# A change to a kernel

A Trainium2 kernel in raw Bass. Each change is traced through the code before it is run; then its result is given, and at the end why.

## The inputs

From the reference program:

~~~python
D_MODEL = 1024
BATCH = 1
SEQ = 256
DEPTH = 1
SSD_WIDTH = D_MODEL
ATTN_WIDTH = D_MODEL
MIX_WIDTH = SSD_WIDTH + ATTN_WIDTH
SSD_HEAD_DIM = 64
SSD_HEADS = SSD_WIDTH // SSD_HEAD_DIM
SSD_GROUPS = 2
SSD_HEADS_PER_GROUP = SSD_HEADS // SSD_GROUPS
SSD_STATE = 128
SSD_CONV = 4
SSD_CHUNK = 128
SSD_CONV_DIM = SSD_WIDTH + 2 * SSD_GROUPS * SSD_STATE
ATTN_HEAD_DIM = 64
ATTN_HEADS = ATTN_WIDTH // ATTN_HEAD_DIM
KV_HEADS = 4
Q_PER_KV = ATTN_HEADS // KV_HEADS
KV_WIDTH = KV_HEADS * ATTN_HEAD_DIM
CMP_BLOCK = 32
CMP_STRIDE = 16
CMP_HIDDEN = 256
SLC_BLOCK = 64
SLC_TOPK = 16
WINDOW = 512
Q_BLOCK = 64
ROPE_THETA = 10000.0
N_GATES = 3
PEER_HEADS = 8
PEER_KEYS = 128
PEER_EXPERTS = PEER_KEYS * PEER_KEYS
PEER_KEY_DIM = 256
PEER_TOPK = 16
PEER_TOKEN_BLOCK = 128
DN_ALPHA = (2 * DEPTH) ** 0.25
DN_BETA = (8 * DEPTH) ** -0.25
LN_EPS = 1e-5
RMS_EPS = 1e-5
NEG_INF = -1e30
BIG = 1e30
IN_PROJ_DIM = sum(SPLIT_SIZES)
kernel_name = "hymba_ssd_nsa_peer_deepnorm"
~~~

The reference program's inputs, by name, type and shape:

~~~text
x: float32 [1, 256, 1024]
w_in: float32 [1, 1024, 5184]
conv_w: float32 [1, 4, 1536]
conv_b: float32 [1, 1536]
dt_bias: float32 [1, 16]
a_log: float32 [1, 16]
d_skip: float32 [1, 16]
ssd_norm_w: float32 [1, 1024]
cmp_pos_k: float32 [1, 32, 64]
cmp_w1_k: float32 [1, 2048, 256]
cmp_w2_k: float32 [1, 256, 64]
cmp_pos_v: float32 [1, 32, 64]
cmp_w1_v: float32 [1, 2048, 256]
cmp_w2_v: float32 [1, 256, 64]
attn_norm_w: float32 [1, 1024]
w_out: float32 [1, 2048, 1024]
ln1_g: float32 [1, 1024]
ln1_b: float32 [1, 1024]
peer_w_query: float32 [1, 1024, 2048]
peer_sub_keys: float32 [1, 8, 2, 128, 128]
peer_u: float32 [1, 16384, 1024]
peer_v: float32 [1, 16384, 1024]
ln2_g: float32 [1, 1024]
ln2_b: float32 [1, 1024]
~~~

## The kernel

This version passes the check below. Parts that the changes do not touch are left out, as marked.

~~~python
import math
from contextlib import ExitStack
import numpy as np
import concourse.bass as bass
from concourse import mybir
P = 128
D = 1024
T = 256
NT = T // P
KD = D // P
NH = 16
HD = 64
NG = 2
NKV = 4
GQ = NH // NKV
CONV_C = 1536
NCONV = CONV_C // P
TAPS = 4
NCMP = 15
CSTRIDE = 16
CLEN = 32
CHID = 256
SLOT = 32
PH = 8
NKEY = 128
TOPK = 16
NEXP = NKEY * NKEY
ALPHA = 2 ** 0.25
EPS = 1e-5
NEG = -1e30
BELOW = -3e38
Z0, XBC0, DT0, Q0, KC0, KS0, G0 = 0, 1024, 2560, 2576, 3600, 4112, 5136
W_IN = 5184
TM_PIECES = [(DT0, 347), (DT0 + 347, 347), (DT0 + 694, 346), (KS0, 358), (KS0 + 358, 357), (KS0 + 715, 357)]
TM_W = sum(n for _, n in TM_PIECES)
TM_Q = Q0 - DT0
TM_KV = KC0 - DT0
TM_G = TM_KV + G0 - KS0
C_ID, C_TRI, C_STRICT, C_MASK = 0, 128, 256, 384
C_ROPE = 512
C_CROPE = C_ROPE + NT * 4 * HD
C_CBIAS = C_CROPE + 2 * HD
C_CVALID = C_CBIAS + NT * NCMP
C_IOTA = C_CVALID + NT * NCMP
C_HEAD = C_IOTA + TOPK
C_ALL = C_HEAD + GQ
WSLOTS = 2
WPIECE = 4096
RING = 8
RING0 = 6
ORDER1 = [6, 7, 2, 3, 4, 5, 0, 1]
STEPS = PH * TOPK
PARTS = 13
PART_EVERY = 8
AHEAD = [3, 1]
S_BANKS = [[0, 1, 2, 5], [0, 1]]
GATE_AT = [0, 5]
TAIL_BANKS = [2, 5]
LAG = 1
DIAGS = 4
TAIL_AT = [[part] for part in range(PARTS)] + [[]] * 3
CHOICE_AT = [[]] * PARTS + [[0, 1], [2, 3], [4, 5, 6]]
CHOOSE_AT = 1
CHOOSE_STEPS = [5, 5, 3, 3, 3, 2, 2]
def constants():
    c = np.zeros((P, C_ALL), np.float32)
    p, f = np.arange(P)[:, None], np.arange(P)[None, :]
    c[:, C_ID:C_ID + P] = p == f
    c[:, C_TRI:C_TRI + P] = p <= f
    c[:, C_STRICT:C_STRICT + P] = p > f
    c[:, C_MASK:C_MASK + P] = np.where(f <= p, 0, NEG)
    inv = np.float32(10000.0) ** (-np.arange(0, HD, 2, dtype=np.float32) / HD)
    def table(pos):
        a = pos.astype(np.float32)[:, None] * inv[None, :]
        cos, sin = np.cos(a), np.sin(a)
        return np.concatenate([cos, cos], 1), np.concatenate([-sin, sin], 1)
    for i in range(NT):
        cos, sin = table(np.arange(P) + i * P)
        at = C_ROPE + i * 4 * HD
        for j, v in enumerate((cos * HD ** -0.5, sin * HD ** -0.5, cos, sin)):
            c[:, at + j * HD:at + (j + 1) * HD] = v
        end = np.arange(NCMP) * CSTRIDE + CLEN - 1
        ok = end[None, :] <= (np.arange(P) + i * P)[:, None]
        c[:, C_CBIAS + i * NCMP:C_CBIAS + (i + 1) * NCMP] = np.where(ok, 0, NEG)
        c[:, C_CVALID + i * NCMP:C_CVALID + (i + 1) * NCMP] = ok
    cos, sin = table(np.arange(NCMP) * CSTRIDE + CLEN - 1)
    c[:NCMP, C_CROPE:C_CROPE + HD] = cos
    c[:NCMP, C_CROPE + HD:C_CROPE + 2 * HD] = sin
    c[:, C_IOTA:C_IOTA + TOPK] = np.arange(TOPK)[None, :]
    c[:, C_HEAD:C_HEAD + GQ] = (np.arange(P)[:, None] // SLOT) == np.arange(GQ)[None, :]
    return c
def units():
    return [(kv, gp, b) for kv in range(NKV) for gp in range(GQ // 2) for b in range(2)]
def bank_plan():
    jobs, turn = {}, [0] * 8
    def add(bank, *name):
        jobs[name] = (bank, turn[bank])
        turn[bank] += 1
    k = 0
    def rotate(*name):
        nonlocal k
        add(k % 6, *name)
        k += 1
    for c in range(NCONV):
        rotate("xbc", c)
    for c in range(4):
        rotate("cmp", c)
# ... lines 108 to 120 left out
    for i in range(NT):
        for half in range(2):
            rotate("xT", i, half)
    rotate("BT")
    rotate("acs")
# ... lines 126 to 154 left out
def layer(nc, x, xT, w_in, conv, prm, normw, posT, w1, w2, w_out, ln, wq, skT, uv, const, out):
    fp = mybir.dt.float32
    u32 = mybir.dt.uint32
    ALU = mybir.AluOpType
    ACT = mybir.ActivationFunctionType
    AX = mybir.AxisListType.X
    J = bank_plan()
    UN = units()
    ctx = ExitStack()
    with ctx:
        def sb(name, shape, dt=fp):
            return ctx.enter_context(nc.sbuf_tensor(name, shape, dt))
        def sem(name):
            return ctx.enter_context(nc.semaphore(name))
# ... lines 169 to 176 left out
        s_all = sb("s_all", [P, (NT * PH + 1) * 2 * NKEY])
# ... lines 178 to 197 left out
        tmp = sb("tmp", [P, 7664])
        def view(at, *shape, src=None, parts=P):
            size = math.prod(shape)
            v = (tmp if src is None else src)[0:parts, at:at + size]
            if len(shape) == 1:
                return v
            names = "abcd"[:len(shape)]
            kw = {n: s for n, s in zip(names[1:], shape[1:])}
            return v.rearrange(f"p ({' '.join(names)}) -> p {' '.join(names)}", **kw)
# ... lines 207 to 212 left out
        tm = view(at_x + (2 * NT + 2) * D, NT, TM_W, src=late)
        xT_sb = view(0, KD, T)
        xbcT = view(2048, NCONV, T + TAPS - 1)
        kd = view(2048 + NCONV * (T + TAPS - 1), 2, NKV, T)
# ... lines 217 to 224 left out
        E = view(2048, NH, P)
# ... lines 226 to 241 left out
        hTails = [view(2 * KD * P, KD, P, src=late), view(6144, KD, P)]
        qtoks = [view(at_x, 2 * PH * NKEY, src=late), view(0, 2 * PH * NKEY)]
        qpTs = [view(at_x + NT * D, 2 * PH, P, src=late), view(2048, 2 * PH, P)]
        r1s = [view(at_x + 2 * NT * D, D, src=late), view(4096, D)]
        junks = [view(at_x, D, src=late), view(5120, D)]
        at_tm = at_x + (2 * NT + 2) * D
# ... lines 248 to 267 left out
        diag = view(kv_place[1] + 256, DIAGS, P, src=late)
        acc2 = view(4096, D)
        outb = [view(5120, D), view(6144, D)]
        topi = sb("topi", [P, 2, TOPK], u32)
        gpos = sb("gpos", [P, 3, TOPK], u32)
        eidx = sb("eidx", [P, 2, TOPK], u32)
        ps = ctx.enter_context(nc.psum_tensor("ps", [P, 8, 512], fp))
        ident = cst[:, C_ID:C_ID + P]
        tri = cst[:, C_TRI:C_TRI + P]
        strict = cst[:, C_STRICT:C_STRICT + P]
        cmask = cst[:, C_MASK:C_MASK + P]
        full = [sem(f"bank{b}_full") for b in range(8)]
        free = [sem(f"bank{b}_free") for b in range(8)]
        w_here = [sem(f"w_here{s}") for s in range(WSLOTS)]
        c_here = sem("c_here")
        x_here = sem("x_here")
        xT_here = sem("xT_here")
        prm_here = sem("prm_here")
        sk_here = sem("sk_here")
        ln_here = sem("ln_here")
        dve_step = sem("dve_step")
        act_step = sem("act_step")
        pool_step = sem("pool_step")
        wout_used = sem("wout_used")
        pads_zero = sem("pads_zero")
        conv_done = sem("conv_done")
        silu_done = sem("silu_done")
# ... lines 295 to 326 left out
        ks_ready = sem("ks_ready")
        ks_used = sem("ks_used")
# ... lines 329 to 339 left out
        def row(slot):
            src, n = ((late, slot), (ring2, slot - 4), (wring, slot - 6))[(slot >= 4) + (slot >= 6)]
            return src[:, n * 2 * D:(n + 1) * 2 * D]
        def place(i, k):
            return k % RING0 if i == 0 else ORDER1[k % RING]
        def arrivals(i, pair, k):
            if i == 0:
                return (pair * 2 * TOPK + k) // RING0 + 1
            before = len(range(place(1, k), STEPS, RING0)) if place(1, k) < RING0 else 0
            return pair * (2 * TOPK // RING) + (before + k // RING + 1)
        def await_full(eng, *name):
            b, n = J[name]
            eng.wait_ge(full[b], n + 1)
            return ps[:, b, :]
        def await_free(eng, *name):
            b, n = J[name]
            if n:
                eng.wait_ge(free[b], n)
            return ps[:, b, :]
        def await_taken(eng, *name):
            b, n = J[name]
            eng.wait_ge(free[b], n + 1)
        def taken(ins, *name):
            ins.then_inc(free[J[name][0]], 1)
        def filled(ins, *name):
            ins.then_inc(full[J[name][0]], 1)
        def await_alone(eng, passed, what, value):
            eng.wait_ge(what, value)
            if not isinstance(value, int):
                eng.sem_inc(passed, 1)
        def bc(ap, axis, n):
            ap = ap.unsqueeze(axis)
            shape = list(ap.shape)
            shape[axis] = n
            return ap.to_broadcast(shape)
        def add_position(eng, w):
            half = CSTRIDE // 2
            for kv in range(NKV):
                for m in range(2):
                    pairs = kd[:, w, kv, m * CSTRIDE:(m + NCMP) * CSTRIDE].rearrange("p (n c j) -> p j c n", c=half, j=2)[:, 0, :, :]
                    rows = slice(m * half, (m + 1) * half)
                    last = eng.tensor_tensor(Xc[:, w, rows, kv * NCMP:(kv + 1) * NCMP], pairs, bc(pos[:, w, rows], 2, NCMP), ALU.add)
            return last
        pieces = []
        for n in range(3):
            pieces.append((w_in[:, XBC0 + 512 * n:XBC0 + 512 * (n + 1)], 512, ("xbc", 4 * n + 3)))
        pieces.append((w_in[:, KC0:KS0], 512, ("cmp", 3)))
        for n, (at, w) in enumerate(TM_PIECES):
            pieces.append((w_in[:, at:at + w], w, ("tm", n, NT - 1)))
        for n in range(2):
            pieces.append((w_in[:, Z0 + 512 * n:Z0 + 512 * (n + 1)], 512, ("z", n, NT - 1)))
        for w in range(2):
            pieces.append((w1[w], CHID, ("hid", w)))
        for i in range(NT):
            for n in range(4):
                pieces.append((w_out[512 * n:512 * (n + 1), :], D, 3 * i + n + 1 if n < 3 else ("mix", i, 1)))
            for n in range(4):
                pieces.append((wq[:, 512 * n:512 * (n + 1)], 512, ("q", i, n)))
        piece_no = iter(range(len(pieces)))
        def piece_view(k):
            src, n, _ = pieces[k]
            rows = src.shape[0] // P
            at = (k % WSLOTS) * WPIECE
            return wring[:, at:at + rows * n].rearrange("p (k n) -> p k n", k=rows)
        block = ctx.enter_context(nc.Block())
        @block.sync
        def _(sp):
            sp.dma_start(xT_sb, xT.rearrange("(k p) t -> p k t", p=P)).then_inc(xT_here, 16)
            for k, (src, n, _) in enumerate(pieces):
                if k == 2:
                    sp.dma_start(cst[:, :], const).then_inc(c_here, 16)
                    sp.dma_start(cw[:, :, :], conv).then_inc(prm_here, 16)
                    sp.dma_start(pr[:, :, :].rearrange("p a n -> p (a n)"), prm.to_broadcast([P, 3 * NH])).then_inc(prm_here, 16)
                    sp.dma_start(nw[:, :], normw).then_inc(prm_here, 16)
                    sp.dma_start(pos[:, :, :], posT).then_inc(prm_here, 16)
                    sp.dma_start(w2s[:, :, :, :].rearrange("p w c n -> p (w c) n"), w2.rearrange("w (c p) n -> p (w c) n", p=P)).then_inc(prm_here, 16)
                if k == 12:
                    sp.dma_start(x_sb[:, :, :], x.rearrange("(i p) n -> p i n", p=P)).then_inc(x_here, 16)
                    sp.dma_start(sk[:, :, :], skT).then_inc(sk_here, 16)
                    for j in range(4):
                        sp.dma_start(lnw[:, j, :], ln[j:j + 1, :].to_broadcast([P, D])).then_inc(ln_here, 16)
                if k >= WSLOTS:
                    end = pieces[k - WSLOTS][2]
                    if isinstance(end, int):
                        sp.wait_ge(wout_used, end)
                    else:
                        await_full(sp, *end)
                sp.dma_start(piece_view(k), src.rearrange("(k p) n -> p k n", p=P)).then_inc(w_here[k % WSLOTS], 16)
            for i in range(NT):
                sp.wait_ge(out_ready, i + 1)
                sp.dma_start(out[i * P:(i + 1) * P, :], outb[i]).then_inc(out_done, 16)
            sp.wait_ge(out_done, 16 * NT)
        @block.tensor
        def _(pe):
            mm = nc.tensor.matmul
            tr = nc.tensor.transpose
            def next_piece():
                k = next(piece_no)
                pe.wait_ge(w_here[k % WSLOTS], 16 * (k // WSLOTS + 1))
                return piece_view(k)
            pe.wait_ge(xT_here, 16)
            for kind, count in (("xbc", NCONV), ("cmp", 4)):
                for c in range(count):
                    if c % 4 == 0:
                        w = next_piece()
                    o = await_free(pe, kind, c)
                    for k in range(KD):
                        last = mm(o[:, 0:T], w[:, k, (c % 4) * P:(c % 4 + 1) * P], xT_sb[:, k, :], start=k == 0, stop=k == KD - 1)
                    filled(last, kind, c)
            for kind, widths in (("tm", [n for _, n in TM_PIECES]), ("z", [512, 512])):
                for n, width in enumerate(widths):
                    w = next_piece()
                    for i in range(NT):
                        o = await_free(pe, kind, n, i)
                        for k in range(KD):
                            last = mm(o[:, 0:width], xT_sb[:, k, i * P:(i + 1) * P], w[:, k, :], start=k == 0, stop=k == KD - 1)
                        filled(last, kind, n, i)
            pe.wait_ge(c_here, 16)
            for w in range(2):
# ... lines 459 to 489 left out
            for i in range(NT):
                for half in range(2):
                    o = await_free(pe, "xT", i, half)
                    for c in range(4):
                        last = tr(o[:, c * P:(c + 1) * P], xc[:, 4 * half + c, i * P:(i + 1) * P], ident)
                    filled(last, "xT", i, half)
            o = await_free(pe, "BT")
            for g in range(NG):
# ... lines 498 to 501 left out
            for i in range(NT):
                for n, m in enumerate((tri, strict)):
                    at = (2 * i + n) * NH
                    last = mm(o[:, at:at + NH], m, a_sb[:, i, :], start=True, stop=True)
            filled(last, "acs")
            for i in range(NT):
# ... lines 508 to 525 left out
                if i == 0:
                    pe.wait_ge(xdd_ready, 1)
                    await_taken(pe, "BT")
                    for g in range(NG):
                        o = await_free(pe, "st", g)
                        filled(mm(o, B_tm[:, g, :], xdd[:, g * 512:(g + 1) * 512], start=True, stop=True), "st", g)
                else:
                    for g in range(NG):
                        await_taken(pe, "st", g)
# ... lines 535 to 537 left out
            def tail(i, part):
                if part == 0:
                    pe.wait_ge(ymix_ready, i + 1)
                    for n in range(4):
                        o = await_free(pe, "mT", i, n)
                        for c in range(4):
                            last = tr(o[:, c * P:(c + 1) * P], ymixes[i][:, (4 * n + c) * P:(4 * n + c + 1) * P], ident)
                        filled(last, "mT", i, n)
                elif part <= 4:
                    n = part - 1
                    if n == 0:
                        mix[:] = [await_free(pe, "mix", i, half) for half in range(2)]
                    w = next_piece()
                    await_taken(pe, "mT", i, n)
                    for c in range(4):
                        for half in range(2):
                            last = mm(mix[half], mixTs[i][:, 4 * n + c, :], w[:, c, half * 512:(half + 1) * 512], start=n + c == 0, stop=n + c == 6)
                            if n + c == 6:
                                filled(last, "mix", i, half)
                    if n < 3:
                        last.then_inc(wout_used, 1)
                elif part == 6:
                    pe.wait_ge(h_ready, i + 1)
                    for n in range(2):
                        o = await_free(pe, "hT", i, n)
                        for c in range(4):
                            last = tr(o[:, c * P:(c + 1) * P], h_sb[:, i, (4 * n + c) * P:(4 * n + c + 1) * P], ident)
                        filled(last, "hT", i, n)
                elif 7 <= part <= 10:
                    n = part - 7
                    if n == 0:
                        for half in range(2):
                            await_taken(pe, "hT", i, half)
                    w = next_piece()
                    o = await_free(pe, "q", i, n)
                    for k in range(KD):
                        last = mm(o, hTails[i][:, k, :], w[:, k, :], start=k == 0, stop=k == KD - 1)
                    filled(last, "q", i, n)
                elif part == 11:
                    for n in range(4):
                        await_taken(pe, "q", i, n)
                        o = await_free(pe, "qpT", i, n)
                        for c in range(4):
                            last = tr(o[:, c * P:(c + 1) * P], qtoks[i][:, (4 * n + c) * P:(4 * n + c + 1) * P], ident)
                        filled(last, "qpT", i, n)
                elif part == 12:
                    pe.wait_ge(sk_here, 16)
                    for n in range(4):
                        await_taken(pe, "qpT", i, n)
                        o = await_free(pe, "s", i, n)
                        for c in range(4):
                            last = mm(o[:, c * NKEY:(c + 1) * NKEY], qpTs[i][:, 4 * n + c, :], sk[:, 4 * n + c, :], start=True, stop=True)
                        filled(last, "s", i, n)
            for i in range(NT):
                pe.wait_ge(qr_ready, i + 1)
                for n in range(4):
                    o = await_free(pe, "qT", i, n)
                    for g in range(4):
                        last = tr(o[0:HD, g * P:(g + 1) * P], qrs[i][:, 4 * n + g, :], ident)
                    filled(last, "qT", i, n)
                for b in range(2):
                    pe.wait_ge(kr_ready, 2 * i + b + 1)
                    o = await_free(pe, "kT", i, b)
                    src = kr if b == 0 else kr2
                    for kv in range(NKV):
                        last = tr(o[0:HD, kv * P:(kv + 1) * P], src[:, kv, :], ident)
# ... lines 604 to 614 left out
                def scores(u):
                    kv, gp, b = UN[u]
                    o = await_free(pe, "S", i, u)
                    for e in range(2):
                        h = kv * GQ + 2 * gp + e
                        n = (i + 1) * P
                        mm(o[:, e * T:e * T + n], qT[:, h, :], kT[:, b, kv, 0:n], start=True, stop=False, skip_group_check=True)
                        last = mm(o[:, e * T + i * P:e * T + n], ident, cmask, start=False, stop=True, skip_group_check=True)
                    filled(last, "S", i, u)
                def values(u):
                    kv, gp, b = UN[u]
                    await_taken(pe, "PT", i, u)
                    for e in range(2):
                        h = kv * GQ + 2 * gp + e
                        o = ps[:, 6 + h // 8, (h % 8) * HD:(h % 8 + 1) * HD]
                        for j in range(i + 1):
                            v = tm[:, j, TM_KV + 256 + 512 * b + kv * HD:TM_KV + 256 + 512 * b + (kv + 1) * HD]
                            last = mm(o, PTs[:, u % 2, e, j, :], v, start=False, stop=b == 1 and j == i, skip_group_check=True)
                    last.then_inc(pv_done, 1)
                if i:
                    pe.wait_ge(o_taken, 2 * i)
                else:
                    await_taken(pe, "vc")
                ahead = AHEAD[i]
# ... lines 639 to 665 left out
            def weighted(i, pair, k, o):
                pe.wait_ge(diag_ready, pair * (2 * TOPK) + (STEPS * i + k + 1))
                v_row = row(place(i, pair * 2 * TOPK + k if i == 0 else k))[:, D:2 * D]
                for n in range(2):
                    last = mm(o[n], diag[:, k % DIAGS, :], v_row[:, n * 512:(n + 1) * 512], start=False, stop=False, skip_group_check=True)
                last.then_inc(row_used, 1)
# ... lines 672 to 690 left out
        def _(act):
            steps = [0]
            def f(out, in_, func, **kw):
                return nc.scalar.activation(out, in_, func, **kw)
            def link(ins):
                steps[0] += 1
                ins.then_inc(act_step, 1)
                act.wait_ge(act_step, steps[0])
            act.wait_ge(pads_zero, 1)
            for c in range(NCONV):
                o = await_full(act, "xbc", c)
                taken(f(xbcT[:, c, TAPS - 1:], o[:, 0:T], ACT.Copy), "xbc", c)
            for c in range(4):
# ... lines 704 to 709 left out
                taken(last, "cmp", c)
            at = 0
            for n, (_, width) in enumerate(TM_PIECES):
                for i in range(NT):
                    o = await_full(act, "tm", n, i)
                    taken(f(tm[:, i, at:at + width], o[:, 0:width], ACT.Copy), "tm", n, i)
                at += width
            for n in range(2):
                for i in range(NT):
# ... lines 719 to 735 left out
            for i in range(NT):
                for half in range(2):
                    o = await_full(act, "xT", i, half)
                    taken(f(x_tm[:, i, half * 512:(half + 1) * 512], o, ACT.Copy), "xT", i, half)
            o = await_full(act, "BT")
            taken(f(B_tm[:, :, :], o[:, 0:NG * P].rearrange("p (g n) -> p g n", g=NG), ACT.Copy), "BT")
            o = await_full(act, "acs")
            taken(f(ea[:, :, :, :], o[:, 0:NT * 2 * NH].rearrange("p (i n h) -> p i n h", i=NT, n=2), ACT.Exp), "acs")
            f(sg[:, :, :], tm[:, :, TM_G:TM_G + 3 * NH], ACT.Sigmoid).then_inc(sg_ready, 1)
            def rms_sum(src, n, width, at, scratch=squares):
                for g in range(n):
                    last = f(scratch[:, g * width:(g + 1) * width], src[:, g * width:(g + 1) * width], ACT.Square, accum_out=st[:, at + g:at + g + 1])
                last.then_inc(sq_ready, 1)
            def root(at, n, value):
                act.wait_ge(ms_ready, value)
                f(st[:, at + 8:at + 8 + n], st[:, at + 4:at + 4 + n], ACT.Sqrt).then_inc(sd_ready, 1)
            def ssd_gate(i):
                act.wait_ge(y_ready, i + 1)
                rms_sum(ymixes[i], NG, 512, 0)
            def ssd_norm(i):
                root(0, NG, i + 1)
            def attention_norm(i):
                act.wait_ge(o_taken, 2 * (i + 1))
                rms_sum(ymixes[i][:, D:2 * D], 1, D, 12, squares if i < NT - 1 else xdd)
                root(12, 1, NT + 2 * i + 1)
            for i in range(NT):
                for n in range(4):
                    o = await_full(act, "seg", i, n)
                    taken(f(E[:, 4 * n:4 * n + 4, :], o.rearrange("p (h l) -> p h l", h=4), ACT.Exp), "seg", i, n)
                if i == 0:
                    for g in range(NG):
                        o = await_full(act, "st", g)
                        taken(f(S0[:, g * 512:(g + 1) * 512], o, ACT.Copy), "st", g)
            def tail(i, part):
                if part == 5:
                    root(24, 1, NT + 2 * i + 2)
                elif part == 6:
                    for n in range(2):
                        o = await_full(act, "hT", i, n)
                        taken(f(hTails[i][:, 4 * n:4 * n + 4, :], o.rearrange("p (h t) -> p h t", h=4), ACT.Copy), "hT", i, n)
                elif 7 <= part <= 10:
                    n = part - 7
                    o = await_full(act, "q", i, n)
                    taken(f(qtoks[i][:, n * 512:(n + 1) * 512], o, ACT.Copy), "q", i, n)
                elif part == 12:
                    for n in range(4):
                        o = await_full(act, "s", i, n)
                        at = i * PH * 2 * NKEY + n * 512
                        taken(f(s_all[:, at:at + 512], o, ACT.Copy), "s", i, n)
            def head_scores(u):
                act.wait_ge(ks_used, u + 1)
                nc.scalar.copy(ks.rearrange("p c n -> p (c n)"), s_all[:, bass.ds(u * (2 * NKEY), 2 * NKEY)]).then_inc(ks_ready, 1)
            def soft(u):
                act.wait_ge(gs_ready, u + 1)
                f(gexp, gtop, ACT.Exp, bias=gsm[:, 0:1], accum_out=gsm[:, 1:2]).then_inc(ge_ready, 1)
            for i in range(NT):
                for n in range(4):
# ... lines 793 to 802 left out
                def exps(u):
                    n = (i + 1) * P
                    act.wait_ge(nm_ready, len(UN) * i + u + 1)
                    o = await_full(act, "S", i, u)
                    if u > ahead:
                        await_full(act, "PT", i, u - ahead - 1)
                    for e in range(2):
                        last = f(Pb[:, u % (ahead + 1), e, 0:n], o[:, e * T:e * T + n], ACT.Exp, bias=nmx[:, u, e:e + 1], accum_out=lsum[:, u, e:e + 1])
                    taken(last, "S", i, u)
                for u in range(-ahead, len(UN)):
# ... lines 813 to 820 left out
                    if u + ahead < len(UN):
                        exps(u + ahead)
                    if i == 0 and u in GATE_AT:
                        ssd_gate(GATE_AT.index(u))
                    if i == 0 and u - 1 in GATE_AT:
                        ssd_norm(GATE_AT.index(u - 1))
                    if i == 1 and u >= 0:
                        for part in TAIL_AT[u]:
                            tail(0, part)
                        if 0 in CHOICE_AT[u]:
                            act.wait_ge(zero_ready, 1)
                            head_scores(0)
                        if 3 in CHOICE_AT[u]:
                            soft(0)
                if i == NT - 1:
                    attention_norm(i)
            def head(i, u, e):
                head_scores(u + 1)
                for k in range(TOPK):
                    act.wait_ge(dot_done, u * TOPK + (k + 1))
                    f(wact[:, e, 0, k:k + 1], hdot[:, e, k:k + 1], ACT.Gelu).then_inc(w_step, 1)
                    if k == CHOOSE_AT + 3:
                        soft(u + 1)
                    if i == 0 and (k + 1) % PART_EVERY == 0 and (u * TOPK + k) // PART_EVERY < PARTS:
                        tail(1, (u * TOPK + k) // PART_EVERY)
            for u in range(PH):
                head(0, u, u % 2)
            root(36, 1, 3 * NT + 1)
            with act.Fori(0, PH // 2) as pair:
                for e in range(2):
                    head(1, pair * 2 + (PH + e), e)
            root(36, 1, 3 * NT + 2)
        @block.vector
        def _(dve):
            V = nc.vector
            steps = [0]
            def link(ins):
                steps[0] += 1
                ins.then_inc(dve_step, 1)
                dve.wait_ge(dve_step, steps[0])
            def tt(out, a, b, op):
                return V.tensor_tensor(out, a, b, op)
            dve.wait_ge(prm_here, 80)
            for c in range(NCONV):
                await_taken(dve, "xbc", c)
                link(V.tensor_scalar(xc[:, c, :], xbcT[:, c, 0:T], cw[:, c, 0:1], cw[:, c, TAPS:TAPS + 1], ALU.mult, ALU.add))
                for k in range(1, TAPS):
                    ins = V.scalar_tensor_tensor(xc[:, c, :], xbcT[:, c, k:k + T], cw[:, c, k:k + 1], xc[:, c, :], ALU.mult, ALU.add)
                    if k < TAPS - 1:
                        link(ins)
                    else:
                        ins.then_inc(conv_done, 1)
            for c in range(2):
# ... lines 874 to 882 left out
            for i in range(NT):
                for n in range(3):
                    await_taken(dve, "tm", n, i)
                q = heads(tm[:, i, TM_Q:TM_Q + D])
                at = C_ROPE + i * 4 * HD
                qc, qs = cst[:, at:at + HD], cst[:, at + HD:at + 2 * HD]
                if i:
                    dve.wait_ge(qr_ready, i)
# ... lines 891 to 914 left out
            taken(tt(kcr2[:, :, HD // 2:HD], o[:, :, 0:HD // 2], bc(cr[:, HD + HD // 2:2 * HD], 1, NKV), ALU.mult), "kc")
            await_taken(dve, "kc")
            tt(kcr, kcr, kcr2, ALU.add).then_inc(kcr_ready, 1)
            o = await_full(dve, "vc")
            for kv in range(NKV):
                last = tt(Vbd[:, kv, :, :], bc(o[:, kv * HD:(kv + 1) * HD], 1, GQ), bc(cst[:, C_HEAD:C_HEAD + GQ], 2, HD), ALU.mult)
            taken(last, "vc")
            def rms(at, n, width, nth, value):
                dve.wait_ge(sq_ready, nth)
                V.tensor_scalar(st[:, at + 4:at + 4 + n], st[:, at:at + n], 1.0 / width, EPS, ALU.mult, ALU.add).then_inc(ms_ready, 1)
                dve.wait_ge(sd_ready, value)
                link(V.reciprocal(st[:, at:at + n], st[:, at + 8:at + 8 + n]))
            def layer_norm(dst, src, scratch, which, at, value):
                for n in range(2):
                    last = V.bn_stats(bn[:, n, :], src[:, n * 512:(n + 1) * 512])
                link(last)
                link(V.bn_aggr(bna[:, :], bn[:, :, :]))
                V.tensor_scalar(st[:, at + 4:at + 5], bna[:, 1:2], EPS, None, ALU.add).then_inc(ms_ready, 1)
                dve.wait_ge(sd_ready, value)
                link(V.reciprocal(st[:, at:at + 1], st[:, at + 8:at + 9]))
                link(V.tensor_scalar(scratch, src, bna[:, 0:1], st[:, at:at + 1], ALU.subtract, ALU.mult))
                link(tt(scratch, scratch, lnw[:, 2 * which, :], ALU.mult))
                return tt(dst, scratch, lnw[:, 2 * which + 1, :], ALU.add)
            def ssd_gate(i):
                y = ymixes[i][:, 0:D]
                for n in range(2):
                    await_taken(dve, "z", n, i)
                tt(y, y, zs[:, i, :], ALU.mult).then_inc(y_ready, 1)
            def ssd_norm(i):
                y = ymixes[i][:, 0:D]
                dve.wait_ge(y_ready, i + 1)
                rms(0, NG, 512, i + 1, i + 1)
                for g in range(NG):
                    last = V.tensor_scalar(y[:, g * 512:(g + 1) * 512], y[:, g * 512:(g + 1) * 512], st[:, g:g + 1], None, ALU.mult)
                link(last)
            for i in range(NT):
# ... lines 951 to 953 left out
                for half in range(2):
                    await_taken(dve, "xT", i, half)
                xi = heads(x_tm[:, i, :])
                tt(heads(xdt), xi, bc(dt[:, i, :], 2, HD), ALU.mult).then_inc(xdt_ready, 1)
# ... lines 958 to 983 left out
            def tail(i, part):
                if part == 0:
                    for n in range(4):
                        o = await_full(dve, "mT", i, n).rearrange("p (c t) -> p c t", c=4)
                        taken(tt(mixTs[i][:, 4 * n:4 * n + 4, :], o, bc(nw[:, 4 * n:4 * n + 4], 2, P), ALU.mult), "mT", i, n)
                elif part == 5:
                    dve.wait_ge(x_here, 16)
                    for n in range(2):
                        o = await_full(dve, "mix", i, n)
                        cols = slice(n * 512, (n + 1) * 512)
                        taken(V.scalar_tensor_tensor(r1s[i][:, cols], x_sb[:, i, cols], ALPHA, o, ALU.mult, ALU.add), "mix", i, n)
                    for n in range(2):
                        await_taken(dve, "mix", i, n)
                    dve.wait_ge(ln_here, 64)
                    layer_norm(h_sb[:, i, :], r1s[i], junks[i], 0, 24, NT + 2 * i + 2).then_inc(h_ready, 1)
                elif part == 11:
                    for n in range(4):
                        o = await_full(dve, "qpT", i, n).rearrange("p (c t) -> p c t", c=4)
                        taken(V.tensor_copy(qpTs[i][:, 4 * n:4 * n + 4, :], o), "qpT", i, n)
            iota = cst[:, C_IOTA:C_IOTA + TOPK]
            def choose(u, par, part):
                count = [sum(CHOOSE_STEPS[:part])]
                def step(ins):
                    count[0] += 1
                    ins.then_inc(loop_step, 1)
                    await_alone(dve, dve_passed, loop_step, u * sum(CHOOSE_STEPS) + count[0])
                cells = lambda ap: ap.rearrange("p (a b) -> p a b", b=TOPK)
                if part <= 1:
# ... lines 1012 to 1018 left out
                    step(V.max_index(topi[:, c, 8:16], top[:, c, 8:16], ks2[:, c, :]))
                elif part == 2:
                    V.tensor_copy(topif, topi[:, :, :]).then_inc(ks_used, 1)
                    grid = cand.rearrange("p (a b) -> p a b", a=TOPK)
                    step(tt(grid, bc(top[:, 0, :], 2, TOPK), bc(top[:, 1, :], 1, TOPK), ALU.add))
                    step(V.max(gtop[:, 0:8], cand))
                    step(V.max_index(gpos[:, 0, 0:8], gtop[:, 0:8], cand))
                elif part == 3:
                    step(V.match_replace(cand2, gtop[:, 0:8], cand, BELOW))
                    step(V.max(gtop[:, 8:16], cand2))
                    V.tensor_scalar(gsm[:, 0:1], gtop[:, 0:1], -1.0, None, ALU.mult).then_inc(gs_ready, 1)
                    step(V.max_index(gpos[:, 0, 8:16], gtop[:, 8:16], cand2))
                elif part == 4:
                    V.tensor_scalar(gpos[:, 1, :], gpos[:, 0, :], 4, None, ALU.logical_shift_right)
                    step(V.tensor_scalar(gpos[:, 2, :], gpos[:, 0, :], TOPK - 1, None, ALU.bitwise_and))
                    step(V.tensor_copy(pij, gpos[:, 1:3, :]))
                    step(tt(cells(hot), bc(pij.rearrange("p c k -> p (c k)"), 2, TOPK), bc(iota, 1, 2 * TOPK), ALU.is_equal))
                elif part == 5:
                    for c in range(2):
                        half = slice(c * TOPK * TOPK, (c + 1) * TOPK * TOPK)
# ... lines 1039 to 1041 left out
                    V.scalar_tensor_tensor(eidx[:, par, :], eij[:, 0, :], float(NKEY), eij[:, 1, :], ALU.mult, ALU.add).then_inc(idx_ready, 1)
                else:
                    dve.wait_ge(ge_ready, u + 1)
                    step(V.reciprocal(gsm[:, 2:3], gsm[:, 1:2]))
                    step(V.tensor_scalar(gate[:, par, :], gexp, gsm[:, 2:3], None, ALU.mult))
                assert count[0] == sum(CHOOSE_STEPS[:part + 1]), count
            def expert_start():
                await_taken(dve, "s", 0, 3)
                link(V.memset(zero, 0.0))
                link(V.memset(s_all[:, NT * PH * 2 * NKEY:], 0.0))
                V.memset(gsm[:, 2:3], 0.0).then_inc(zero_ready, 1)
                V.memset(gsm[:, 3:4], 0.0).then_inc(ks_used, 1)
                V.memset(gsm[:, 1:2], 0.0).then_inc(row_used, RING)
            def attention_norm(i):
                y = ymixes[i][:, D:2 * D]
                rms(12, 1, D, NT + i + 1, NT + 2 * i + 1)
                V.tensor_scalar(y, y, st[:, 12:13], None, ALU.mult).then_inc(ymix_ready, 1)
            for i in range(NT):
# ... lines 1060 to 1077 left out
                def maxima(u):
                    o = await_full(dve, "S", i, u)
                    V.tensor_reduce(nmx[:, u, :], o.rearrange("p (e t) -> p e t", e=2)[:, :, 0:(i + 1) * P], AX, ALU.max, negate=True).then_inc(nm_ready, 1)
                ahead = AHEAD[i]
                for u in range(-ahead, len(UN)):
# ... lines 1083 to 1092 left out
                    if u + ahead < len(UN):
                        maxima(u + ahead)
                    if i == 0 and u in GATE_AT:
                        ssd_gate(GATE_AT.index(u))
                    if i == 0 and u - 1 in GATE_AT:
                        ssd_norm(GATE_AT.index(u - 1))
                    if i == 1 and u >= 0:
                        for part in TAIL_AT[u]:
                            tail(0, part)
                        for part in CHOICE_AT[u]:
                            if part == 0:
                                expert_start()
# ... lines 1105 to 1111 left out
            def weigh(u, e, k):
                dve.wait_ge(w_step, u * TOPK + (k + 1))
                dve.wait_ge(row_used, u * TOPK + (k + 1 + RING - DIAGS))
                V.tensor_scalar(diag[:, k % DIAGS, :], ident, wact[:, e, 0, k:k + 1], gate[:, e, k:k + 1], ALU.mult, ALU.mult).then_inc(diag_ready, 1)
            def head(i, u, pair, e):
                weighed = 0
                for k in range(TOPK):
                    n = e * TOPK + k
                    slot = place(i, pair * 2 * TOPK + n if i == 0 else n)
                    dve.wait_ge(row_here[slot], 16 * arrivals(i, pair, n))
                    if not (isinstance(u, int) and u + k == 0):
                        dve.wait_ge(dot_done, u * TOPK + k)
                    V.tensor_tensor_reduce(out=dotj, in0=row(slot)[:, 0:D], in1=h_sb[:, i, :], scale=1.0, scalar=0.0,
                                           op0=ALU.mult, op1=ALU.add, accum_out=hdot[:, e, k:k + 1]).then_inc(dot_done, 1)
                    part = (u * TOPK + k) // PART_EVERY if i == 0 and (k + 1) % PART_EVERY == 0 else PARTS
                    upto = k + 1 if part < PARTS or k == TOPK - 1 else max(weighed, k + 1 - LAG)
                    for j in range(weighed, upto):
                        weigh(u, e, j)
                    weighed = upto
                    if CHOOSE_AT <= k < CHOOSE_AT + len(CHOOSE_STEPS):
                        choose(u + 1, 1 - e, k - CHOOSE_AT)
                    if part < PARTS:
                        tail(1, part)
            def finish(i):
                for n in range(2):
                    o = await_full(dve, "y", i, n)
                    part = slice(n * 512, (n + 1) * 512)
                    taken(V.scalar_tensor_tensor(acc2[:, part], h_sb[:, i, part], ALPHA, o, ALU.mult, ALU.add), "y", i, n)
                for n in range(2):
                    await_taken(dve, "y", i, n)
                layer_norm(outb[i], acc2, acc2, 1, 36, 3 * NT + i + 1).then_inc(out_ready, 1)
            for u in range(PH):
                head(0, u, u // 2, u % 2)
            finish(0)
            with dve.Fori(0, PH // 2) as pair:
                for e in range(2):
                    head(1, pair * 2 + (PH + e), pair, e)
            finish(1)
        @block.gpsimd
        def _(pool):
            G = nc.gpsimd
            steps = [0]
            def link(ins):
                steps[0] += 1
                ins.then_inc(pool_step, 1)
                pool.wait_ge(pool_step, steps[0])
            G.memset(xbcT[:, :, 0:TAPS - 1], 0.0).then_inc(pads_zero, 1)
            G.memset(hTr.rearrange("p c k g n -> p (c k g n)"), 0.0).then_inc(hTr_zero, 1)
            pool.wait_ge(prm_here, 80)
            for c in range(2, 4):
                await_taken(pool, "cmp", c)
            add_position(G, 1).then_inc(X_ready[1], 1)
            pool.wait_ge(c_here, 16)
            for i in range(NT):
                for n in range(3, len(TM_PIECES)):
                    await_taken(pool, "tm", n, i)
                if i:
                    for b in range(2):
                        await_full(pool, "kT", i - 1, b)
                else:
                    for w in range(2):
                        await_full(pool, "hid", w)
                at = C_ROPE + i * 4 * HD + 2 * HD
                kc, ksin = cst[:, at:at + HD], cst[:, at + HD:at + 2 * HD]
                for b, dst in enumerate((kr, kr2)):
                    src = tm[:, i, TM_KV + 512 * b:TM_KV + 512 * b + NKV * HD].rearrange("p (h d) -> p h d", d=HD)
                    G.tensor_tensor(krt[:, :, 0:HD // 2], src[:, :, HD // 2:HD], bc(ksin[:, 0:HD // 2], 1, NKV), ALU.mult)
                    G.tensor_tensor(krt[:, :, HD // 2:HD], src[:, :, 0:HD // 2], bc(ksin[:, HD // 2:HD], 1, NKV), ALU.mult)
                    link(G.tensor_tensor(dst, src, bc(kc, 1, NKV), ALU.mult))
                    G.tensor_tensor(dst, dst, krt, ALU.add).then_inc(kr_ready, 1)
                    pool.wait_ge(kr_ready, 2 * i + b + 1)
                if i:
                    await_full(pool, "pcT", i - 1)
                else:
                    pool.wait_ge(ssd_used, 1)
                G.memset(Pc.rearrange("p h n -> p (h n)"), 0.0).then_inc(pc_zero, 1)
            def gathers(i, u, pair, e):
                pool.wait_ge(idx_ready, u + 1)
                for k in range(TOPK):
                    n = e * TOPK + k
                    slot = place(i, pair * 2 * TOPK + n if i == 0 else n)
                    if i or u * TOPK + k >= RING0:
                        await_alone(pool, pool_passed, row_used, u * TOPK + (k + 1 + (RING - RING0 if i == 0 else 0)))
                    G.indirect_dma_start(row(slot), None, uv, bass.IndirectOffsetOnAxis(eidx[:, e, k:k + 1], 0)).then_inc(row_here[slot], 16)
            for u in range(PH):
                gathers(0, u, u // 2, u % 2)
            await_full(pool, "q", NT - 1, 3)
            with pool.Fori(0, PH // 2) as pair:
                for e in range(2):
                    gathers(1, pair * 2 + (PH + e), pair, e)
_INPUTS = ["x", "xT", "w_in", "conv", "prm", "normw", "posT", "w1", "w2", "w_out", "ln", "wq", "skT", "uv", "const"]
def arrange(x, w_in, conv_w, conv_b, dt_bias, a_log, d_skip, ssd_norm_w, cmp_pos_k, cmp_w1_k, cmp_w2_k,
# ... lines 1204 to 1206 left out
    return {
        "x": a(x), "xT": a(x).T, "w_in": a(w_in),
        "conv": np.concatenate([a(conv_w), a(conv_b)[None]]).reshape(TAPS + 1, NCONV, P).transpose(2, 1, 0),
        "prm": np.concatenate([a(dt_bias), a(a_log), a(d_skip)])[None],
# ... lines 1211 to 1217 left out
def kernel(**inputs):
    import concourse.bacc as bacc
    from concourse.bass_utils import run_bass_kernel_spmd
    nc = bacc.Bacc("TRN2", target_bir_lowering=False, num_devices=1)
    arrays = {f"in_{n}": np.ascontiguousarray(v) for n, v in arrange(**inputs).items()}
    args = [nc.dram_tensor(f"in_{n}", arrays[f"in_{n}"].shape, mybir.dt.float32, kind="ExternalInput").ap() for n in _INPUTS]
    out = nc.dram_tensor("out", (T, D), mybir.dt.float32, kind="ExternalOutput").ap()
    layer(nc, *args, out)
    r = run_bass_kernel_spmd(nc, [arrays], core_ids=[0])
    return r.results[0]["out"].reshape(1, T, D)
~~~

## The check

Each version is built for the chip and then run in the instruction-level simulator with its race detector on. The run must end, and the outputs must be finite and agree with the reference within bounds. A version can fail by a data race, a semaphore race, a deadlock, NaN or inf, wrong values, a read of memory that it has not written, or a refusal by the build. The simulator fills memory that was never written with NaN and refuses most reads of bytes that still belong to an earlier tile.

## Change 1, to the kernel above

~~~diff
--- before.py
+++ after.py
@@ -50,7 +50,7 @@
 RING0 = 6
 ORDER1 = [6, 7, 2, 3, 4, 5, 0, 1]
 STEPS = PH * TOPK
-PARTS = 13
+PARTS = 14
 PART_EVERY = 8
 AHEAD = [3, 1]
 S_BANKS = [[0, 1, 2, 5], [0, 1]]
@@ -58,8 +58,8 @@
 TAIL_BANKS = [2, 5]
 LAG = 1
 DIAGS = 4
-TAIL_AT = [[part] for part in range(PARTS)] + [[]] * 3
-CHOICE_AT = [[]] * PARTS + [[0, 1], [2, 3], [4, 5, 6]]
+TAIL_AT = [[0, 1]] + [[part] for part in range(2, PARTS)] + [[]] * 3
+CHOICE_AT = [[]] * (PARTS - 1) + [[0, 1], [2, 3], [4, 5, 6]]
 CHOOSE_AT = 1
 CHOOSE_STEPS = [5, 5, 3, 3, 3, 2, 2]
 def constants():
@@ -279,6 +279,7 @@
         full = [sem(f"bank{b}_full") for b in range(8)]
         free = [sem(f"bank{b}_free") for b in range(8)]
         w_here = [sem(f"w_here{s}") for s in range(WSLOTS)]
+        first_here = [sem(f"first_here{c}") for c in range(4)]
         c_here = sem("c_here")
         x_here = sem("x_here")
         xT_here = sem("xT_here")
@@ -404,7 +405,6 @@
         block = ctx.enter_context(nc.Block())
         @block.sync
         def _(sp):
-            sp.dma_start(xT_sb, xT.rearrange("(k p) t -> p k t", p=P)).then_inc(xT_here, 16)
             for k, (src, n, _) in enumerate(pieces):
                 if k == 2:
                     sp.dma_start(cst[:, :], const).then_inc(c_here, 16)
@@ -424,7 +424,13 @@
                         sp.wait_ge(wout_used, end)
                     else:
                         await_full(sp, *end)
-                sp.dma_start(piece_view(k), src.rearrange("(k p) n -> p k n", p=P)).then_inc(w_here[k % WSLOTS], 16)
+                if k == 0:
+                    for c in range(4):
+                        sp.dma_start(piece_view(0)[:, :, c * P:(c + 1) * P], src[:, c * P:(c + 1) * P].rearrange("(k p) n -> p k n", p=P)).then_inc(first_here[c], 16)
+                        if c == 0:
+                            sp.dma_start(xT_sb, xT.rearrange("(k p) t -> p k t", p=P)).then_inc(xT_here, 16)
+                else:
+                    sp.dma_start(piece_view(k), src.rearrange("(k p) n -> p k n", p=P)).then_inc(w_here[k % WSLOTS], 16)
             for i in range(NT):
                 sp.wait_ge(out_ready, i + 1)
                 sp.dma_start(out[i * P:(i + 1) * P, :], outb[i]).then_inc(out_done, 16)
@@ -435,7 +441,8 @@
             tr = nc.tensor.transpose
             def next_piece():
                 k = next(piece_no)
-                pe.wait_ge(w_here[k % WSLOTS], 16 * (k // WSLOTS + 1))
+                if k:
+                    pe.wait_ge(w_here[k % WSLOTS], 16 * (k // WSLOTS + k % WSLOTS))
                 return piece_view(k)
             pe.wait_ge(xT_here, 16)
             for kind, count in (("xbc", NCONV), ("cmp", 4)):
@@ -443,6 +450,8 @@
                     if c % 4 == 0:
                         w = next_piece()
                     o = await_free(pe, kind, c)
+                    if kind == "xbc" and c < 4:
+                        pe.wait_ge(first_here[c], 16)
                     for k in range(KD):
                         last = mm(o[:, 0:T], w[:, k, (c % 4) * P:(c % 4 + 1) * P], xT_sb[:, k, :], start=k == 0, stop=k == KD - 1)
                     filled(last, kind, c)
@@ -556,15 +565,15 @@
                                 filled(last, "mix", i, half)
                     if n < 3:
                         last.then_inc(wout_used, 1)
-                elif part == 6:
+                elif part == 7:
                     pe.wait_ge(h_ready, i + 1)
                     for n in range(2):
                         o = await_free(pe, "hT", i, n)
                         for c in range(4):
                             last = tr(o[:, c * P:(c + 1) * P], h_sb[:, i, (4 * n + c) * P:(4 * n + c + 1) * P], ident)
                         filled(last, "hT", i, n)
-                elif 7 <= part <= 10:
-                    n = part - 7
+                elif 8 <= part <= 11:
+                    n = part - 8
                     if n == 0:
                         for half in range(2):
                             await_taken(pe, "hT", i, half)
@@ -573,14 +582,14 @@
                     for k in range(KD):
                         last = mm(o, hTails[i][:, k, :], w[:, k, :], start=k == 0, stop=k == KD - 1)
                     filled(last, "q", i, n)
-                elif part == 11:
+                elif part == 12:
                     for n in range(4):
                         await_taken(pe, "q", i, n)
                         o = await_free(pe, "qpT", i, n)
                         for c in range(4):
                             last = tr(o[:, c * P:(c + 1) * P], qtoks[i][:, (4 * n + c) * P:(4 * n + c + 1) * P], ident)
                         filled(last, "qpT", i, n)
-                elif part == 12:
+                elif part == 13:
                     pe.wait_ge(sk_here, 16)
                     for n in range(4):
                         await_taken(pe, "qpT", i, n)
@@ -769,15 +778,15 @@
             def tail(i, part):
                 if part == 5:
                     root(24, 1, NT + 2 * i + 2)
-                elif part == 6:
+                elif part == 7:
                     for n in range(2):
                         o = await_full(act, "hT", i, n)
                         taken(f(hTails[i][:, 4 * n:4 * n + 4, :], o.rearrange("p (h t) -> p h t", h=4), ACT.Copy), "hT", i, n)
-                elif 7 <= part <= 10:
-                    n = part - 7
+                elif 8 <= part <= 11:
+                    n = part - 8
                     o = await_full(act, "q", i, n)
                     taken(f(qtoks[i][:, n * 512:(n + 1) * 512], o, ACT.Copy), "q", i, n)
-                elif part == 12:
+                elif part == 13:
                     for n in range(4):
                         o = await_full(act, "s", i, n)
                         at = i * PH * 2 * NKEY + n * 512
@@ -924,12 +933,13 @@
                 V.tensor_scalar(st[:, at + 4:at + 4 + n], st[:, at:at + n], 1.0 / width, EPS, ALU.mult, ALU.add).then_inc(ms_ready, 1)
                 dve.wait_ge(sd_ready, value)
                 link(V.reciprocal(st[:, at:at + n], st[:, at + 8:at + 8 + n]))
-            def layer_norm(dst, src, scratch, which, at, value):
+            def statistics(src, at):
                 for n in range(2):
                     last = V.bn_stats(bn[:, n, :], src[:, n * 512:(n + 1) * 512])
                 link(last)
                 link(V.bn_aggr(bna[:, :], bn[:, :, :]))
                 V.tensor_scalar(st[:, at + 4:at + 5], bna[:, 1:2], EPS, None, ALU.add).then_inc(ms_ready, 1)
+            def layer_norm(dst, src, scratch, which, at, value):
                 dve.wait_ge(sd_ready, value)
                 link(V.reciprocal(st[:, at:at + 1], st[:, at + 8:at + 9]))
                 link(V.tensor_scalar(scratch, src, bna[:, 0:1], st[:, at:at + 1], ALU.subtract, ALU.mult))
@@ -994,9 +1004,11 @@
                         taken(V.scalar_tensor_tensor(r1s[i][:, cols], x_sb[:, i, cols], ALPHA, o, ALU.mult, ALU.add), "mix", i, n)
                     for n in range(2):
                         await_taken(dve, "mix", i, n)
+                    statistics(r1s[i], 24)
+                elif part == 6:
                     dve.wait_ge(ln_here, 64)
                     layer_norm(h_sb[:, i, :], r1s[i], junks[i], 0, 24, NT + 2 * i + 2).then_inc(h_ready, 1)
-                elif part == 11:
+                elif part == 12:
                     for n in range(4):
                         o = await_full(dve, "qpT", i, n).rearrange("p (c t) -> p c t", c=4)
                         taken(V.tensor_copy(qpTs[i][:, 4 * n:4 * n + 4, :], o), "qpT", i, n)
@@ -1139,6 +1151,7 @@
                     taken(V.scalar_tensor_tensor(acc2[:, part], h_sb[:, i, part], ALPHA, o, ALU.mult, ALU.add), "y", i, n)
                 for n in range(2):
                     await_taken(dve, "y", i, n)
+                statistics(acc2, 36)
                 layer_norm(outb[i], acc2, acc2, 1, 36, 3 * NT + i + 1).then_inc(out_ready, 1)
             for u in range(PH):
                 head(0, u, u // 2, u % 2)
~~~

### Trace

1. Hunks in order.
 - `PARTS` 13→14. `TAIL_AT` becomes `[[0, 1]]`, `[2]`..`[13]`, three empties. `CHOICE_AT` gets 13 empties.
 - Four new semaphores `first_here[c]`.
 - SP: piece 0 becomes four column DMAs into `wring`, and the xT load moves behind the first.
 - PE: `next_piece` has a new count, and there is a wait on `first_here[c]` for xbc 0..3.
 - PE and ACT: hT, q, qpT and s move to parts 7, 8–11, 12, 13.
 - DVE: `layer_norm` is split into `statistics` (part 5 and `finish`) and the rest (part 6). qpT moves to part 12.

2. Do the piece DMAs cover the right bytes? `piece_view(0)` is [128, 8, 512], and each DMA writes `[:, :, c*128:(c+1)*128]` from a [1024,128] slice viewed as [128, 8, 128]. Shapes agree, dim 0 is the partition, and runs are 512 B. Each DMA has its own semaphore counted to 16, which is the rule in the Trainium skill's DMA page (one semaphore per transfer in flight). Matmul c reads only columns c*128..; it follows `pe.wait_ge(first_here[c], 16)` and the `xT_here` wait. Closed.

3. Are the counts on `w_here` right? Slot 0 no longer gets piece 0. k=1: 16*(0+1)=16, first on slot 1. k=2: 16*(1+0)=16, first on slot 0. k=3: 32. k=4: 32. The last piece is k=26 (11 pieces up to hid give 0..10, then 16 more): 16*13=208, and slot 0 has received pieces 2..26, which is 13. Closed by the formula.

4. Can piece 2 overwrite piece 0 while a quarter is still landing? SP waits for `await_full(sp, "xbc", 3)`. That matmul comes after PE's four `first_here` waits, so all four writes and all reads are before it. The later DMAs on slot 0 still wait for the readers of the previous piece. Closed.

5. Table lengths: `TAIL_AT` 1+12+3=16, `CHOICE_AT` 13+3=16, and `UN` has 16 units. Part 13 is at u=12, `expert_start` at u=13. Its `await_taken(dve, "s", 0, 3)` therefore has its producer earlier on ACT and PE. Tile 0 closes.

6. Does `[0, 1]` at u=0 deadlock? PE part 1 waits for mT taken, which DVE part 0 does at the same u. Nothing in DVE's part 0 waits for mix. The mix jobs come after the mT jobs in either layout. The PE lines around the calls are left out, but the printed tail lines make no cycle. `wout_used` still counts 1..3 per tile in the same order.

7. Split layer norm: `statistics(r1s[i], 24)` writes `bn`, `bna` and `st[28]`. ACT part 5 writes `st[32]`, and DVE part 6 waits `sd_ready`, then reads `bna`, linked earlier by `link(V.bn_aggr(...))`. Does anything touch `bna` between? For tile 0 parts 5 and 6 are at u=4 and u=5, with only attention work printed there. For tile 1 they are at steps 47 and 55, with dots, weighs and choose between. `finish(0)` comes after step 127. `r1s[1]` (tmp 4096..5119) shares bytes with `acc2`, also used only in `finish`. The order of `ms_ready` and `sd_ready` increments is unchanged. PE part 7 waits `h_ready`. Closed.

8. Tile 1 in `head(0, u, ...)`: a part runs where (k+1)%8==0, as part (16u+k)//8. Part 0 at step 7, part 6 at step 55, part 11 at step 95, part 13 at step 111, which is u=6, k=15. The former last part 12 ran at step 103, u=6, k=7. All parts still fit in 128 steps. Pool's `await_full(pool, "q", NT - 1, 3)` is still produced, at step 95.

9. Who reads the scores of tile 1 first? ACT `head(0, 7, ...)` begins with `head_scores(8)`, which copies `s_all[:, 2048:2304]`. Those bytes are written by ACT's `taken(f(s_all[:, at:at + 512], o, ACT.Copy), "s", i, n)` with i=1, n=0, at=2048. Producer and reader are now almost adjacent on ACT: copies n=0,1,2,3, then the `ks_used` wait, then the read.

10. Does the wait `act.wait_ge(ks_used, u + 1)` order them? For u=8 it needs 9. `expert_start` gives 1, and choose(0)..choose(7) give one each at part 2. choose(7) runs in DVE's head(0, 6), part 2 at k=3, which is step 99. The value 9 can stand well before step 111, so this wait says nothing about the score copies.

11. What ordered it before? Copies at step 103, then gelu of k=8 with `w_step`. DVE's weigh of j=8 at k=9 waits for that, DVE's dot of k=10 follows, and ACT waits `dot_done` for k=10 long before `head_scores(8)`. That round trip through DVE proved the copies complete. With part 13 at k=15 no gelu stands between the copies and `head_scores(8)`, so the round trip is gone.

12. Is issue order on ACT enough? The Trainium skill's VectorE page reports stale same-engine read-after-write without a semaphore, including a ScalarE accumulator output used as the next op's scale. Strict FIFO issue does not give visibility. The kernel treats it likewise: for tile 0 the same read goes through `act.wait_ge(zero_ready, 1)`, which DVE raises only after `await_taken(dve, "s", 0, 3)`. Tile 1 has no counterpart.

13. Could another wait close it? ACT's `await_full` for s 1..3 orders PE's matmul, and PE waits only `await_taken(pe, "qpT", i, n)` and `await_free` of that job's bank. If s 2 or s 3 shares the bank of s 0, that `await_free` waits for the n=0 copy and the fill carries it back to ACT. If the four s jobs have four banks, as `rotate` over six would give, no such edge exists. The tail lines of `bank_plan` are left out, so this edge cannot be claimed. The printed lines hold no wait for this write.

14. Other readers: `head_scores(9)` and later run after gelu and dot round trips. choose(8) on DVE waits `ks_ready`, so it follows the ACT copy of `ks`, and inherits only step 9's hazard.

15. Weighing: the DMA split, counts, tables and norm split close. The one open place is the read in `head_scores(8)` of `s_all` just after `tail(1, 13)`, with its former ordering through `dot_done` removed. The forecast is a data race reported on `s_all`; the remaining doubt is whether the unseen bank assignment supplies the edge.

Verdict before the run: it fails with a data race (chance of passing: 42 in 100).

### Result

The version failed with a data race.

~~~text
RaceCondition: Single-core race (core 0)
READ(s_all) without proper synchronization with prior op WRITE(s_all) which is Activation instruction #341, but this READ is only synchronized with Activation instructions through #340.
Prior Instruction I-2820 : ACT Activation wait:S[bank3_full]>=34 out=[dt.float32@s_all_set+2048:[[4352, 128], [1, 512]]] in=[dt.float32@ps_set+1536:[[4096, 128], [1, 512]], 0, 1, 0] func=ActivationFunctionType.Copy  update:S[bank3_free]++1
Current Instruction I-2828 : ACT TensorCopy wait:S[ks_used]>=9 out=[dt.float32@late_set+11344:[[13440, 128], [1, 256]]] in=[dt.float32@s_all_set+2048:[[4352, 128], [1, 256]]]  update:S[ks_ready]++1
~~~

## Trying a fix

Steps 9 to 13 found it: I-2820 (ACT #341, `bank3_full`>=34) is the n=0 score copy; I-2828 is `head_scores(8)`, reading `s_all` at 2048 behind only `ks_used`>=9, synchronized through #340. ACT must wait for its copies' own `free` increments; inside part 13 this serves both tiles.

~~~diff
--- before.py
+++ after.py
@@ -792,4 +792,6 @@
                         at = i * PH * 2 * NKEY + n * 512
                         taken(f(s_all[:, at:at + 512], o, ACT.Copy), "s", i, n)
+                    for n in range(4):
+                        await_taken(act, "s", i, n)
             def head_scores(u):
                 act.wait_ge(ks_used, u + 1)
~~~

Each copy raises its bank's `free` on completion, and `await_taken` waits for exactly that count, so `head_scores(8)` and later reads follow all four copies. A later job's increment on the same bank follows PE's `await_free`, hence the counted ones, so no semaphore race is expected. ACT waits only for instructions already issued, so no cycle arises. The remaining risk is a second fault in left-out lines or beyond I-2828. Chance of passing: 88 in 100.

The patched version passed the check.

The passing run confirms that an order on ACT was missing and that the four waits supply it; the patched version was not run on a chip. The patch cures the fault and keeps the change, but makes ACT wait after part 13 for all four copies of each tile, which is more than the fault needs. Tile 0 already had `zero_ready`, and `head_scores(8)` needs only `await_taken(act, "s", 1, 0)`; that narrower form was not run. The count named in the try is a threshold: `wait_ge` passes at that count or more.

## Why change 1 failed

The rule of the check is that issue order on ACT alone does not order a write before a read; it comes from the message. Before the change, the gelu, weigh and dot round trip through DVE supplied that order.

Chip harm is unsettled. The Trainium skill's VectorE page measures stale same-engine reads, but one intervening DVE op removed them. Here three ACT copies lie between, and no run shows that form on ScalarE.

The trace in hindsight. Steps 9 to 11 decided it and hold.

Step 3 is false in its numbers: "11 pieces up to hid give 0..10" and "The last piece is k=26". The pieces up to hid are 3+1+6+2+2 = 14, so the last is k=29. That waits for 16·(14+1) = 240 on slot 1, met by fifteen pieces. k=28 waits for 224 on slot 0, met by fourteen. The formula still holds.

Step 13 left open an edge through the left-out part of `bank_plan`. The first result settles that no bank edge ordered the n=0 copy.

To carry over. When pipeline parts are renumbered so that a producer moves next to a reader on the same engine, name the wait that proves the write complete, and check whether it was only a round trip through instructions that used to lie between them.
